# A change to a kernel

A Trainium2 kernel in Tile. Each change is traced through the code before it is run; then its result is given, and at the end why.

## The inputs

From the reference program:

~~~python
D_MODEL = 1024
BATCH = 1
SEQ = 256
DEPTH = 2
NSA_HEADS = 8
NSA_KV_HEADS = 2
NSA_GROUP = NSA_HEADS // NSA_KV_HEADS
NSA_HEAD_DIM = 64
CMP_BLOCK = 32
CMP_STRIDE = 16
CMP_HIDDEN = 128
SLC_BLOCK = 64
N_SELECTED = 16
WINDOW = 512
Q_BLOCK = 128
GDN_HEADS = 4
GDN_HEAD_DIM = 128
GDN_CHUNK = 64
CONV_WIDTH = 4
D_FF = 2816
PLE_DIM = 256
ROPE_THETA = 10000.0
EPS = 1e-6
FORCE_SCORE = 1e6
NEG_INF = -1e30
NSA_WIDTH = NSA_HEADS * NSA_HEAD_DIM
NSA_KV_WIDTH = NSA_KV_HEADS * NSA_HEAD_DIM
GDN_WIDTH = GDN_HEADS * GDN_HEAD_DIM
D_MIX = NSA_WIDTH + GDN_WIDTH
IN_SIZES = (NSA_WIDTH, NSA_KV_WIDTH, NSA_KV_WIDTH, NSA_KV_WIDTH, NSA_KV_WIDTH,
            NSA_KV_WIDTH, NSA_KV_WIDTH, 3 * NSA_HEADS, 3 * GDN_WIDTH, GDN_WIDTH,
            GDN_HEADS, GDN_HEADS)
D_IN = sum(IN_SIZES)
kernel_name = 'hybrid_nsa_gdn_macaron_ple'
~~~

The reference program's inputs, by name, type and shape:

~~~text
x: float32 [1, 256, 1024]
p: float32 [2, 1, 256, 256]
ffn1_norm: float32 [2, 1024]
ffn1_w1: float32 [2, 1024, 2816]
ffn1_w3: float32 [2, 1024, 2816]
ffn1_w2: float32 [2, 2816, 1024]
mix_norm: float32 [2, 1024]
w_in: float32 [2, 1024, 3360]
cmp_pe_k: float32 [2, 32, 64]
cmp_pe_v: float32 [2, 32, 64]
cmp_k_w1: float32 [2, 2048, 128]
cmp_k_w2: float32 [2, 128, 64]
cmp_v_w1: float32 [2, 2048, 128]
cmp_v_w2: float32 [2, 128, 64]
gdn_conv: float32 [2, 4, 1536]
gdn_a_log: float32 [2, 4]
gdn_dt_bias: float32 [2, 4]
gdn_norm: float32 [2, 128]
w_out: float32 [2, 1024, 1024]
ffn2_norm: float32 [2, 1024]
ffn2_w1: float32 [2, 1024, 2816]
ffn2_w3: float32 [2, 1024, 2816]
ffn2_w2: float32 [2, 2816, 1024]
ple_norm: float32 [2, 1024]
ple_gate: float32 [2, 1024, 1024]
ple_proj: float32 [2, 256, 1024]
final_norm: float32 [1024]
~~~

## The kernel

This version passes the check below.

~~~python
import math
from contextlib import ExitStack
import numpy as np
import concourse.bass as bass
import concourse.tile as tile
from concourse import mybir
from concourse._compat import with_exitstack
F32 = mybir.dt.float32
F32R = mybir.dt.float32r
BF = mybir.dt.bfloat16
AF = mybir.ActivationFunctionType
OP = mybir.AluOpType
AX = mybir.AxisListType
PSUM = bass.MemoryType.PSUM
L = 2
D = 1024
S = 256
NT = 2
FF = 2816
NCH = FF // 256
NKD = FF // 128
EPS = 1e-6
NEG = -1e30
NCMP = 15
UNIT = 2048
HALF_UNIT = 1024
C_CUM, C_SUF, C_LEV = 0, 128, 256
C_IDC = C_LEV + 6 * 64
C_INC = C_IDC + 64
C_COS = C_INC + 128
C_SIN = C_COS + 128
C_TRI = C_SIN + 128
C_CM = C_TRI + 128
C_VAL = C_CM + 32
C_KV = C_VAL + 2
C_END = C_KV + 8
S_CONV = 0
S_GN = S_CONV + 48
S_PE = S_GN + 1
S_W2 = S_PE + 32
S_ALOG = S_W2 + 128
S_DT = S_ALOG + 4
S_END = S_DT + 4
def constants():
    c = np.zeros((128, C_END), np.float32)
    a = np.arange(128)
    r, q = a[:, None], a[None, :]
    c[:, C_CUM:C_CUM + 128] = r <= q
    c[:, C_SUF:C_SUF + 128] = r > q
    j, i = a[:, None] % 64, np.arange(64)[None, :]
    for n in range(6):
        b = 1 << n
        c[:, C_LEV + n * 64:C_LEV + (n + 1) * 64] = \
            (j // (2 * b) == i // (2 * b)) & ((i // b) % 2 == 1) & ((j // b) % 2 == 0)
    c[:, C_IDC:C_IDC + 64] = i == j
    c[:, C_INC:C_INC + 128] = np.where(q >= r, 0.0, NEG)
    inv = (np.float32(1.0) / (np.float32(10000.0) ** (np.arange(0, 64, 2, dtype=np.float32) / np.float32(64))))
    ang = np.arange(S, dtype=np.float32)[:, None] * inv.astype(np.float32)[None, :]
    cos = np.cos(np.concatenate([ang, ang], -1)).astype(np.float32)
    sin = np.sin(np.concatenate([-ang, ang], -1)).astype(np.float32)
    c[:, C_COS:C_COS + 128] = cos.reshape(2, 128, 64).transpose(1, 0, 2).reshape(128, 128)
    c[:, C_SIN:C_SIN + 128] = sin.reshape(2, 128, 64).transpose(1, 0, 2).reshape(128, 128)
    c[:, C_TRI:C_TRI + 128] = np.where(q <= r, 0.0, NEG)
    for t in range(NT):
        end = np.arange(16) * 16 + 31 + 1000 * (np.arange(16) == NCMP)
        c[:, C_CM + t * 16:C_CM + (t + 1) * 16] = np.where(end[None, :] <= (a + 128 * t)[:, None], 0.0, NEG)
        c[:, C_VAL + t] = (a + 128 * t) >= 31
    c[:, C_KV:C_KV + 8] = a[:, None] // 16 == np.arange(8)[None, :]
    return c
def w_in_columns():
    q0, kc, vc, ks, vs, kw, vw, gn, qkv, zg, a_in, b_in = np.cumsum(
        [0, 512, 128, 128, 128, 128, 128, 128, 24, 1536, 512, 4]).tolist()
    rng = lambda s, n: np.arange(s, s + n)
    qp = np.concatenate([rng(q0 + 64 * (kv * 4 + i), 64) for i in range(4) for kv in range(2)])
    return np.concatenate([
        rng(a_in, 4), rng(b_in, 4), rng(gn, 24), rng(kc, 128), rng(vc, 128),
        rng(qkv + 512, 512), rng(ks, 128), rng(kw, 128), rng(vs, 128), rng(vw, 128),
        qp, rng(qkv, 512), rng(qkv + 1024, 512), rng(zg, 512)])
def w_out_rows():
    rng = lambda s, n: np.arange(s, s + n)
    return np.concatenate([rng(64 * (kv * 4 + i), 64) for i in range(4) for kv in range(2)] + [rng(512, 512)])
def lay_out(i):
    f = {k: np.asarray(v) for k, v in i.items()}
    o = {}
    o["x"] = f["x"].reshape(NT, 128, D)
    o["pT"] = f["p"].reshape(L, S, 2, 128).transpose(0, 3, 2, 1).reshape(L, 128, 2 * S)
    kt = lambda w: w.reshape(w.shape[0], -1, 128, w.shape[-1])
    for n in (1, 2):
        w13 = np.stack([kt(f[f"ffn{n}_w1"]).reshape(L, 8, 128, NCH, 256),
                        kt(f[f"ffn{n}_w3"]).reshape(L, 8, 128, NCH, 256)], 4)
        w13 = w13.reshape(L, 2, 4, 128, NCH, 512).transpose(0, 4, 1, 3, 2, 5)
        o[f"up{n}"] = w13.reshape(L, NCH * 2, 128, UNIT)
        w2 = kt(f[f"ffn{n}_w2"]).reshape(L, NCH, 2, 128, D).transpose(0, 1, 3, 2, 4)
        o[f"dn{n}"] = w2.reshape(L, NCH, 128, UNIT)
    win = f["w_in"][:, :, w_in_columns()]
    win = win.reshape(L, 2, 4, 128, 3360)
    o["win0"] = win[..., :288].transpose(0, 3, 1, 2, 4).reshape(L, 128, 8 * 288)
    o["win"] = win[..., 288:].reshape(L, 2, 4, 128, 6, 512).transpose(0, 4, 1, 3, 2, 5).reshape(L, 12, 128, UNIT)
    pairs = lambda w: kt(w).reshape(L, -1, 2, 128, D).transpose(0, 1, 3, 2, 4).reshape(L, -1, 128, UNIT)
    o["wout"] = pairs(f["w_out"][:, w_out_rows()])
    o["gate"] = pairs(f["ple_gate"])
    o["proj"] = pairs(f["ple_proj"])
    o["cw1"] = np.stack([f["cmp_k_w1"].reshape(L, 16, 128, 128), f["cmp_v_w1"].reshape(L, 16, 128, 128)], 1) \
        .transpose(0, 1, 3, 2, 4).reshape(L, 2, 128, UNIT)
    gains = np.stack([f[n] for n in ("ffn1_norm", "mix_norm", "ffn2_norm", "ple_norm")], 1)
    gains = gains.reshape(L, 4, 8, 128).transpose(0, 3, 1, 2).reshape(L, 128, 32)
    conv = f["gdn_conv"].reshape(L, 4, 12, 128).transpose(0, 3, 2, 1).reshape(L, 128, 48)
    pe = np.stack([f["cmp_pe_k"], f["cmp_pe_v"]], 1).reshape(L, 2, 16, 128).transpose(0, 3, 1, 2).reshape(L, 128, 32)
    w2 = np.concatenate([f["cmp_k_w2"], f["cmp_v_w2"]], -1)
    row = lambda v: np.broadcast_to(v[:, None, :], (L, 128, 4))
    o["first"] = np.concatenate([np.eye(128, dtype=np.float32), gains[0], gains[1]], -1)
    o["small"] = np.concatenate([conv, f["gdn_norm"][:, :, None], pe, w2,
                                 row(f["gdn_a_log"]), row(f["gdn_dt_bias"])], -1)
    o["fin"] = f["final_norm"].reshape(1, D)
    o["cst"] = constants()
    return {k: np.ascontiguousarray(v, dtype=np.float32) for k, v in o.items()}
class Stream:
    def __init__(self, k, units, ahead):
        self.k, self.units, self.ahead = k, units, ahead
        self.issued, self.taken, self.ready = 0, 0, []
    def issue(self, step=HALF_UNIT):
        ap, cols = self.units[self.issued]
        self.issued += 1
        k, nc = self.k, self.k.nc
        raw = k.tile("raw", [128, UNIT])
        if step == HALF_UNIT:
            nc.sync.dma_start(raw[:, :cols], ap)
        parts = []
        for a in range(0, cols, HALF_UNIT):
            e = min(cols - a, HALF_UNIT)
            if step < HALF_UNIT:
                nc.sync.dma_start(raw[:, a:a + e], ap[:, a:a + e])
            hi, lo = k.tile("hi", [128, HALF_UNIT], F32R), k.tile("lo", [128, HALF_UNIT], F32R)
            for s in range(0, e, step):
                f = min(e, s + step)
                nc.scalar.activation(hi[:, s:f], raw[:, a + s:a + f], AF.Copy)
                nc.vector.tensor_tensor(lo[:, s:f], raw[:, a + s:a + f], hi[:, s:f].bitcast(F32), op=OP.subtract)
            parts.append((hi, lo))
        self.ready.append(lambda c, n: [p[:, c % HALF_UNIT:c % HALF_UNIT + n] for p in parts[c // HALF_UNIT]])
    def next(self):
        while self.issued < len(self.units) and self.issued <= self.taken + self.ahead:
            self.issue()
        self.taken += 1
        return self.ready.pop(0)
class Kern:
    TAGS = dict(raw=(3, 8192), hi=(5, 4096), lo=(5, 4096), xT=(4, 4096), g=(6, 4096), g2=(8, 2048), n=(8, 4096),
                n2=(2, 2048), z=(3, 4096), z0=(1, 2304), m2=(3, 2048), mn=(3, 2048), junk=(1, 1024), ab=(3, 1024))
    pe = 0.0
    ORDER = ("gv", "kv", "q", "gq")
    BANKS = dict(A=2, G=2, N=4)
    def __init__(self, ctx, tc, a, out, stages, dbg=None):
        self.tc, self.nc, self.a, self.out = tc, tc.nc, a, out
        self.dbg = dbg or {}
        pool = lambda name, **kw: ctx.enter_context(tc.tile_pool(name=name, bufs=1, **kw))
        self.cp, self.tp = pool("c"), pool("t")
        self.ps = pool("ps", space=PSUM)
        self.to_come = list(stages)
        self.start(stages)
        for s in stages:
            if s[0] in ("ffn", "mixer", "ple"):
                self.to_come.pop(0)
                getattr(self, s[0])(*s[1:])
    def tile(self, tag, shape, dt=F32, name=None):
        bufs, size = self.TAGS[tag]
        assert int(np.prod(shape[1:])) * (2 if dt == BF else 4) <= size, (tag, shape)
        return self.tp.tile(shape, dt, tag=tag, bufs=bufs, name=name or tag)
    def tiny(self, cols, name, bufs=2):
        return self.tp.tile([128, cols], F32, tag=name, bufs=bufs, name=name)
    def bank(self, tag, shape):
        return self.ps.tile(shape, F32, tag=tag, bufs=self.BANKS[tag], name="b" + tag)
    def start(self, stages):
        nc, a = self.nc, self.a
        self.first = self.cp.tile([128, 128 + 32 * L], F32, name="first")
        nc.sync.dma_start(self.first, a["first"])
        self.ident = self.first[:, :128]
        self.mhalf = self.cp.tile([128, 8], F32, name="mhalf")
        nc.vector.memset(self.mhalf, -0.5)
        nc.scalar.activation(self.tile("junk", [128, 8], F32), self.mhalf, AF.Silu)
        self.x = [self.cp.tile([128, D], F32, name=f"x{t}") for t in range(NT)]
        self.w = Stream(self, self.units(stages), 3)
        for t in range(NT):
            nc.sync.dma_start(self.x[t], a["x"][t])
            for h in range(2):
                self.advance(t, h, False)
            if stages[0][0] == "ffn":
                self.w.issue(512)
        for t in range(NT):
            for h in range(2):
                r = self.rms(t, h)
            self.coming[1].append(r)
        self.c = None
    def constants(self):
        if self.c is not None:
            return
        nc, a = self.nc, self.a
        self.c = self.cp.tile([128, C_END], F32, name="cst")
        nc.sync.dma_start(self.c, a["cst"])
        self.sm = self.cp.tile([128, L, S_END], F32, name="small")
        nc.sync.dma_start(self.sm, a["small"].rearrange("l p c -> p l c"))
        self.ones = self.cp.tile([128, 1], F32, name="ones")
        nc.gpsimd.memset(self.ones, 1.0)
        self.half = self.cp.tile([128, NT, 4], F32, name="half")
        nc.gpsimd.memset(self.half, 0.5)
        self.idb = self.cp.tile([128, 128], BF, name="idb")
        nc.gpsimd.tensor_copy(self.idb, self.ident)
        self.mask = self.cp.tile([128, 128], BF, name="mask")
        nc.gpsimd.tensor_copy(self.mask, self.c[:, C_TRI:C_TRI + 128])
        self.maskc = self.cp.tile([128, NT, 16], BF, name="maskc")
        nc.gpsimd.tensor_copy(self.maskc.rearrange("p t n -> p (t n)"), self.c[:, C_CM:C_CM + 32])
    def units(self, stages):
        a = self.a
        units = []
        for s in stages:
            if s[0] == "ffn":
                _, l, n = s
                units += [(a[f"up{n}"][l, u], UNIT) for u in range(2 * NCH)]
                units += [(a[f"dn{n}"][l, u], UNIT) for u in range(NCH)]
            elif s[0] == "mixer":
                l = s[1]
                units += [(a["win"][l, u], UNIT) for u in range(2)]
                units += [(a["win0"][l][:, u * 288:min(8, u + 3) * 288], min(3, 8 - u) * 288) for u in (0, 3, 6)]
                for name in self.ORDER + ("zg",):
                    c = 2 * ("gk", "kv", "q", "gq", "gv", "zg").index(name)
                    units += [(a["win"][l, u], UNIT) for u in (c, c + 1)]
                units += [(a["wout"][l, u], UNIT) for u in range(4)]
            elif s[0] == "ple":
                l = s[1]
                units += [(a["proj"][l, 0], UNIT)]
                units += [(a["gate"][l, u], UNIT) for u in range(4)]
        return units
    def took(self, out, passes):
        self.pe += max(64, int(np.prod(out.shape[1:]))) * passes / (2400.0 if out.shape[0] > 64 else 4800.0)
    def mm(self, out, lhsT, rhs, start=True, stop=True, part=False):
        self.nc.tensor.matmul(out, lhsT, rhs, start=start, stop=stop, skip_group_check=part)
        self.took(out, 4 if lhsT.dtype == F32 else 1)
    def tr(self, out, x, n=128):
        self.nc.tensor.transpose(out, x, self.ident[:n, :n])
        self.took(out, 2)
    def mm3(self, out, xh, xl, wh, wl, first, last, part=False):
        self.mm(out, xh, wh, first, False, part)
        self.mm(out, xh, wl, False, False, part)
        self.mm(out, xl, wh, False, last, part)
    def rms(self, t, h):
        nc = self.nc
        junk = self.tile("junk", [128, 512], BF)
        if h == 0:
            self.ss = self.tiny(2, f"ss{t}")
        nc.scalar.activation(junk, self.x[t][:, h * 512:(h + 1) * 512], AF.Square, scale=D ** -0.5,
                             accum_out=self.ss[:, h:h + 1])
        if h == 0:
            return
        r = self.tiny(1, f"r{t}")
        nc.gpsimd.tensor_scalar(r, self.ss[:, 0:1], self.ss[:, 1:2], EPS, op0=OP.add, op1=OP.add)
        nc.gpsimd.tensor_tensor(r, r, self.mhalf[:, :1], op=OP.pow)
        return r
    def parts(self, tags, n):
        hi, lo = [[self.tile(tag, [128, 4, S], F32R) for tag in tags] for _ in range(2)]
        return hi, lo, lambda k, t: tuple(p[k // 4][:, k % 4, t * 128:(t + 1) * 128] for p in (hi, lo))
    def advance(self, t, h, rms=True):
        nc = self.nc
        kind, *of = self.to_come[0]
        if kind in ("final", "dump"):
            return getattr(self, kind)(t, h)
        if t == 0 and h == 0:
            n = dict(ffn=2 * (of[-1] - 1), mixer=1, ple=3)[kind]
            self.gain = self.first[:, 128 + 32 * of[0] + 8 * n:136 + 32 * of[0] + 8 * n]
            self.coming = self.parts(["n" if kind == "ple" else "xT"] * 2, 8), []
        (hi, lo, _), rs = self.coming
        cs = slice(t * 128, (t + 1) * 128)
        b = self.bank("G", [128, 4, 128])
        for i in range(4):
            k = h * 4 + i
            self.tr(b[:, i, :], self.x[t][:, k * 128:(k + 1) * 128])
        for i in range(4):
            g = self.gain[:, h * 4 + i:h * 4 + i + 1]
            nc.scalar.activation(hi[h][:, i, cs], b[:, i, :], AF.Copy, scale=g)
            nc.vector.scalar_tensor_tensor(lo[h][:, i, cs], b[:, i, :], g, hi[h][:, i, cs].bitcast(F32),
                                           op0=OP.mult, op1=OP.subtract)
        if rms:
            r = self.rms(t, h)
            if h:
                rs.append(r)
    def arrived(self):
        (_, _, get), rs = self.coming
        return get, rs
    def rows(self, xT, cols, tmajor, bs, kt=4):
        us = [self.w.next() for _ in range(0, 8, kt)]
        bs += [self.bank("A", [128, 512]) for _ in range(NT)]
        order = [(t, k) for t in range(NT) for k in range(8)] if tmajor else \
            [(t, k) for h in range(0, 8, kt) for t in range(NT) for k in range(h, min(8, h + kt))]
        for t, k in order:
            self.mm3(bs[t][:, :cols], *xT(k, t), *us[k // kt]((k % kt) * cols, cols), k == 0, k == 7)
            yield 0.0
    def pairs(self, xT, nu, tail, ready=None):
        bs = {}
        def mm(t, h, k, u):
            if (t, h) not in bs:
                bs[t, h] = self.bank("N", [128, 512])
            self.mm3(bs[t, h], *xT(k, t), *u((k % 2) * D + h * 512, 512), k == 0, k == 2 * nu - 1)
        for i in range(nu - tail):
            u = self.w.next()
            for t in range(NT):
                for k in (2 * i, 2 * i + 1):
                    for h in range(2):
                        mm(t, h, k, u)
                        yield 0.0
        us = [(i, self.w.next()) for i in range(nu - tail, nu)]
        if ready:
            yield from ready()
        for t in range(NT):
            for h in range(2):
                for i, u in us:
                    for k in (2 * i, 2 * i + 1):
                        mm(t, h, k, u)
                yield t, h, bs[t, h]
    def ffn(self, l, n):
        nc = self.nc
        xT, r = self.arrived()
        hh, hl, hT = self.parts("gggnnz", NKD)
        for c in range(NCH):
            if c == 1:
                self.constants()
            bs = []
            for _ in self.rows(xT, 512, True, bs):
                pass
            for t in range(NT):
                s = self.tile("m2", [128, 256])
                nc.scalar.activation(s, bs[t][:, :256], AF.Silu, scale=r[t])
                h = self.tile("m2", [128, 256])
                nc.vector.scalar_tensor_tensor(h, bs[t][:, 256:], r[t], s, op0=OP.mult, op1=OP.mult)
                b = self.bank("G", [128, 2, 128])
                for i in range(2):
                    self.tr(b[:, i, :], h[:, i * 128:(i + 1) * 128])
                k = (2 * c) % 4
                o = (slice(None), slice(k, k + 2), slice(t * 128, (t + 1) * 128))
                nc.scalar.activation(hh[c // 2][o], b, AF.Copy)
                nc.vector.tensor_tensor(hl[c // 2][o], b, hh[c // 2][o].bitcast(F32), op=OP.subtract)
        for t, h, b in filter(bool, self.pairs(hT, NCH, 2)):
            xs = self.x[t][:, h * 512:(h + 1) * 512]
            nc.vector.scalar_tensor_tensor(xs, b, 0.5, xs, op0=OP.mult, op1=OP.add)
            self.advance(t, h)
    def ple(self, l):
        nc = self.nc
        praw = self.tile("m2", [128, 2, S])
        nc.scalar.dma_start(praw, self.a["pT"][l].rearrange("p (k t) -> p k t", k=2))
        ph, pl = self.tile("n2", [128, 2, S], F32R), self.tile("n2", [128, 2, S], F32R)
        nc.scalar.activation(ph, praw, AF.Copy)
        nc.vector.tensor_tensor(pl, praw, ph.bitcast(F32), op=OP.subtract)
        pp = [self.tile("n", [128, D]) for _ in range(NT)]
        pT = lambda k, t: (ph[:, k, t * 128:(t + 1) * 128], pl[:, k, t * 128:(t + 1) * 128])
        for t, h, b in filter(bool, self.pairs(pT, 1, 1)):
            nc.scalar.activation(pp[t][:, h * 512:(h + 1) * 512], b, AF.Copy)
        xT, r = self.arrived()
        hr = [self.tiny(1, f"hr{t}") for t in range(NT)]
        for t in range(NT):
            nc.gpsimd.tensor_scalar(hr[t], r[t], 0.5, None, op0=OP.mult)
        for t, h, b in filter(bool, self.pairs(xT, 4, 2)):
            g = self.tile("m2", [128, 512])
            nc.scalar.activation(g, b, AF.Tanh, scale=hr[t])
            cs = slice(h * 512, (h + 1) * 512)
            nc.vector.scalar_tensor_tensor(g, g, 1.0, pp[t][:, cs], op0=OP.add, op1=OP.mult)
            nc.vector.scalar_tensor_tensor(self.x[t][:, cs], g, 0.5, self.x[t][:, cs], op0=OP.mult, op1=OP.add)
            self.advance(t, h)
    def final(self, t, h):
        nc = self.nc
        cs = slice(h * 512, (h + 1) * 512)
        if t == 0 and h == 0:
            self.fin = self.tile("g", [128, D])
            nc.scalar.dma_start(self.fin, self.a["fin"].to_broadcast([128, D]))
        if h == 0:
            self.y = self.tile("g", [128, D])
            nc.gpsimd.tensor_tensor(self.y[:, cs], self.x[t][:, cs], self.fin[:, cs], op=OP.mult)
            return
        ss, r = self.tiny(1, f"ss{t}"), self.tiny(1, f"r{t}")
        nc.scalar.activation(self.tile("g", [128, D], BF), self.x[t], AF.Square, scale=D ** -0.5, accum_out=ss)
        nc.gpsimd.tensor_scalar(ss, ss, EPS, None, op0=OP.add)
        nc.gpsimd.tensor_tensor(r, ss, self.mhalf[:, :1], op=OP.pow)
        nc.scalar.activation(self.y[:, :512], self.y[:, :512], AF.Copy, scale=r)
        nc.scalar.dma_start(self.out[t][:, :512], self.y[:, :512])
        nc.vector.scalar_tensor_tensor(self.y[:, cs], self.x[t][:, cs], r, self.fin[:, cs], op0=OP.mult, op1=OP.mult)
        nc.sync.dma_start(self.out[t][:, cs], self.y[:, cs])
    def dump(self, t, h):
        if h:
            self.nc.sync.dma_start(self.out[t], self.x[t])
    def weave(self, *streams):
        now, live = 0.0, [[g, 0.0] for g in streams]
        while live:
            s = next((s for s in live if s[1] <= now), None)
            if s is None:
                now = min(s[1] for s in live)
                continue
            self.pe = 0.0
            try:
                lag = next(s[0])
            except StopIteration:
                live.remove(s)
                continue
            now += self.pe
            s[1] = now + (0.1 if lag is False else lag * self.LAG)
            assert now < 1000
    LAG = 1.4
    RANK = "tavpqkn"
    def mixer(self, l):
        nc = self.nc
        self.l = l
        self.constants()
        xT, rr = self.arrived()
        z, g = {}, {}
        def chunk(name, silu=False, cols=512, kt=4, tmajor=False):
            bs = []
            yield from self.rows(xT, cols, tmajor, bs, kt)
            o = self.tile("z0", [128, NT, 288]) if cols < 512 else self.tile("z", [128, NT, 512], name=name)
            for t, b in enumerate(bs):
                nc.scalar.activation(o[:, t], b[:, :cols], AF.Copy, scale=rr[t])
                if silu:
                    self.silu2(o[:, t])
            z[name] = o
            yield 0.0
        def dense():
            yield from chunk("c", cols=288, kt=3)
            for name in self.ORDER:
                yield from chunk(name)
            yield from chunk("zg", True)
        def until(d, name, lag=0.0):
            while name not in d:
                yield False
            yield lag
        def gates():
            yield from until(z, "c", 1.0)
            yield from self.gates(g, z["c"])
        def keys():
            yield 1.0
            yield from self.conv(g, "k", z["gk"], 4)
            yield from self.gdn_keys(g)
            yield from until(g, "gc", 1.0)
            yield from self.gdn_decays(g)
            yield from self.gdn_inverse(g)
            yield from until(g, "vb", 1.0)
            yield from until(g, "attn")
            yield from self.gdn_scan(g)
            yield from until(z, "zg", 1.0)
            yield from self.gdn_finish(g, z["zg"])
        def queries():
            yield from until(z, "gq", 1.0)
            yield from self.conv(g, "q", z["gq"], 0)
            yield from until(g, "ke", 1.0)
            yield from self.gdn_queries(g)
        def values():
            yield from until(z, "gv", 1.0)
            yield from self.conv(g, "v", z["gv"], 8)
            yield from until(g, "k2")
            yield from self.gdn_values(g)
        def attention():
            cw1 = []
            for i in range(2):
                for h in range(2):
                    c = self.tile("n", [128, 8, 128], name="cw1")
                    nc.sync.dma_start(c, self.a["cw1"][l, i][:, h * 1024:(h + 1) * 1024]
                                      .rearrange("p (m j) -> p m j", m=8))
                    cw1.append(c)
            yield from until(z, "c", 1.0)
            yield from self.compress(g, z["c"], cw1)
            yield from until(z, "kv", 1.0)
            yield from self.nsa_prepare(g, "nk", lambda t: z["kv"][:, t, :256], 4, "n2")
            yield from until(z, "q", 1.0)
            yield from self.nsa_prepare(g, "nq", lambda t: z["q"][:, t], 8, "n")
            yield from self.nsa(g, z["kv"])
        def project():
            yield from until(g, "nsa", 1.0)
            oT = lambda k, t: g["nsa"](k, t) if k < 4 else g["gdn"](k - 4, t)
            for got in self.pairs(oT, 4, 2, lambda: until(g, "gdn", 1.0)):
                if not isinstance(got, tuple):
                    yield got
                    continue
                t, h, b = got
                xs = self.x[t][:, h * 512:(h + 1) * 512]
                nc.vector.tensor_tensor(xs, b, xs, op=OP.add)
                self.advance(t, h)
                yield 0.0
        for _ in chunk("gk", tmajor=True):
            pass
        streams = dict(k=keys(), t=gates(), q=queries(), v=values(), a=attention(), n=dense(), p=project())
        self.weave(*[streams[c] for c in self.RANK])
    def sigmoid(self, out, x):
        nc = self.nc
        nc.scalar.activation(out, x, AF.Exp, scale=-1.0)
        nc.vector.tensor_scalar(out, out, 1.0, None, op0=OP.add)
        nc.vector.reciprocal(out, out)
    def t8(self, name):
        return self.tp.tile([128, NT, 4], F32, tag=name, bufs=1, name=name)
    def gates(self, o, z0):
        nc, l, t8 = self.nc, self.l, self.t8
        sg = self.tp.tile([128, NT, 28], F32, tag="sg", bufs=1, name="sg")
        x, e, w, p = t8("gx"), t8("ge"), t8("gw"), t8("gp")
        dt = self.sm[:, l, None, S_DT:S_DT + 4].to_broadcast([128, NT, 4])
        nc.vector.tensor_tensor(x, z0[:, :, 0:4], dt, op=OP.add)
        nc.vector.tensor_scalar(w, x, -1.0, None, op0=OP.mult)
        nc.vector.tensor_tensor(w, w, x, op=OP.min)
        nc.scalar.activation(e, w, AF.Exp)
        self.sigmoid(sg, z0[:, :, 4:32])
        nc.vector.tensor_scalar(w, e, 2.0, None, op0=OP.add)
        nc.vector.reciprocal(w, w)
        nc.vector.tensor_tensor(e, e, w, op=OP.mult)
        nc.vector.tensor_tensor(w, e, e, op=OP.mult)
        nc.vector.tensor_scalar(p, w, 1.0 / 17, None, op0=OP.mult)
        for n in range(15, 1, -2):
            nc.vector.scalar_tensor_tensor(p, p, 1.0 / n, w, op0=OP.add, op1=OP.mult)
        nc.vector.scalar_tensor_tensor(p, p, 1.0, e, op0=OP.add, op1=OP.mult)
        nc.vector.tensor_scalar(x, x, 0.0, None, op0=OP.max)
        nc.vector.scalar_tensor_tensor(p, p, 2.0, x, op0=OP.mult, op1=OP.add)
        ea = self.tp.tile([128, 4], F32, tag="ea", bufs=1, name="ea")
        nc.scalar.activation(ea, self.sm[:, l, S_ALOG:S_ALOG + 4], AF.Exp)
        ld = t8("ld")
        nc.vector.scalar_tensor_tensor(ld, p, -1.0, ea[:, None, :].to_broadcast([128, NT, 4]),
                                       op0=OP.mult, op1=OP.mult)
        b = self.bank("G", [128, 2, NT, 4])
        yield 5.0
        self.mm(b[:, 0], self.c[:, C_CUM:C_CUM + 128], ld)
        self.mm(b[:, 1], self.c[:, C_SUF:C_SUF + 128], ld)
        gc = self.tp.tile([128, 2, NT, 4], F32, tag="gc", bufs=1, name="gc")
        nc.vector.tensor_copy(gc, b)
        ge = t8("gce")
        nc.scalar.activation(ge, gc[:, 1], AF.Exp)
        o.update(beta=sg[:, :, 0:4], g=sg[:, :, 4:28], gc=gc[:, 0], ekd=ge[:, 0])
        yield 0.5
    def rope(self, z, t, nh):
        nc = self.nc
        o, u = (self.tile("mn", [128, nh, 64]) for _ in range(2))
        tab = lambda c, n: self.c[:, None, c + 64 * t:c + 64 * t + n].to_broadcast([128, nh, n])
        nc.vector.tensor_tensor(o, z, tab(C_COS, 64), op=OP.mult)
        for h in (0, 32):
            nc.gpsimd.tensor_tensor(u[:, :, h:h + 32], z[:, :, 32 - h:64 - h], tab(C_SIN + h, 32), op=OP.mult)
        nc.vector.tensor_tensor(o, o, u, op=OP.add)
        return o
    def compress(self, g, z0, cw1):
        nc, l = self.nc, self.l
        head = lambda t, c: z0[:, t, c:c + 128].rearrange("p (h d) -> p h d", h=2)
        kc = [self.rope(head(t, 32), t, 2) for t in range(NT)]
        vc = [head(t, 160) for t in range(NT)]
        kcm = [self.tp.tile([128, 2, 16], F32R, tag=f"kcm{i}", bufs=1, name=f"kcm{i}") for i in range(2)]
        vcm = self.tp.tile([128, 8, 64], F32, tag="vcm", bufs=1, name="vcm")
        blks = []
        yield 2.0
        for i, src in enumerate((kc, vc)):
            b = self.bank("N", [128, 2, 128])
            for kv in range(2):
                for t in range(NT):
                    for par in range(2):
                        self.mm(b[par * 64:par * 64 + 64, kv, t * 64:t * 64 + 64], src[t][:, kv, :],
                                self.ident[:, par::2])
            xs = self.tile("mn", [128, 2, 128])
            nc.scalar.activation(xs, b, AF.Copy)
            blk = self.tile("mn", [128, 16, 2, 16])
            nc.gpsimd.memset(blk, 0.0)
            pe = self.sm[:, l, S_PE + 16 * i:S_PE + 16 * i + 16]
            for kv in range(2):
                win = bass.AP(tensor=xs.tensor, offset=xs[:, kv, :].offset,
                              ap=[list(xs.ap[0]), [1, 16], [8, NCMP]])
                nc.vector.tensor_tensor(blk[:, :, kv, :NCMP], win, pe[:, :, None].to_broadcast([128, 16, NCMP]),
                                        op=OP.add)
            blks.append(blk)
            yield 0.0 if i == 0 else 2.0
        hb = self.bank("N", [64, 128])
        for m in range(16):
            for i in range(2):
                self.mm(hb[32 * i:32 * i + 32], blks[i][:, m].rearrange("p k n -> p (k n)"),
                        cw1[i * 2 + m // 8][:, m % 8, :], m == 0, m == 15)
            if m % 4 == 3:
                yield 0.0 if m < 15 else 2.0
        h = self.tile("mn", [64, 128])
        self.sigmoid(h, hb)
        nc.vector.tensor_tensor(h, h, hb, op=OP.mult)
        b = self.bank("N", [128, 2, 2, 16])
        self.tr(b.rearrange("p i k n -> p (i k n)"), h, 64)
        hT = self.tile("mn", [128, 2, 2, 16])
        nc.scalar.activation(hT, b, AF.Copy)
        yield 0.6
        w2 = [self.sm[:, l, S_W2 + 64 * i:S_W2 + 64 * i + 64] for i in range(2)]
        kb = self.bank("N", [128, NCMP])
        vb = self.bank("N", [128, 64])
        for kv in range(2):
            self.mm(kb[kv * 64:kv * 64 + 64], w2[0], hT[:, 0, kv, :NCMP])
        hv = self.tile("mn", [128, 4, 2, 16])
        nc.gpsimd.tensor_copy(hv, hT[:, 1:2].to_broadcast([128, 4, 2, 16]))
        self.mm(vb, hv.rearrange("p r k n -> p (r k n)"), w2[1])
        for p in range(2):
            nc.gpsimd.memset(kcm[p].rearrange("p a n -> p (a n)").bitcast(F32), 0.0)
        for kv, R in enumerate(self.HALF):
            hi, lo = (p[R, kv, :NCMP] for p in kcm)
            nc.vector.tensor_copy(hi, kb[R])
            nc.vector.tensor_tensor(lo, kb[R], hi.bitcast(F32), op=OP.subtract)
        nc.vector.tensor_tensor(vcm, vb[:, None, :].to_broadcast([128, 8, 64]),
                                self.c[:, C_KV:C_KV + 8, None].to_broadcast([128, 8, 64]), op=OP.mult)
        g.update(kcm=kcm, vcm=vcm)
        yield 0.5
    def silu2(self, y):
        u = self.tile("m2", [128, 512])
        self.nc.scalar.activation(u, y, AF.Tanh, scale=0.5)
        self.nc.vector.scalar_tensor_tensor(y, u, 1.0, y, op0=OP.add, op1=OP.mult)
    def conv(self, g, name, z, f0):
        nc, l = self.nc, self.l
        y = self.tile("g", [128, 4, S], name="y")
        for f2 in range(2):
            b = self.bank("G", [128, 2, S])
            for i in range(2):
                for t in range(NT):
                    f = f2 * 2 + i
                    self.tr(b[:, i, t * 128:(t + 1) * 128], z[:, t, f * 128:(f + 1) * 128])
            yield 0.3
            for i in range(2):
                f = f2 * 2 + i
                w = lambda s: self.sm[:, l, S_CONV + (f0 + f) * 4 + 3 - s:S_CONV + (f0 + f) * 4 + 4 - s]
                nc.scalar.activation(y[:, f], b[:, i], AF.Copy, scale=w(0))
                for s in range(1, 4):
                    nc.vector.scalar_tensor_tensor(y[:, f, s:], b[:, i, :S - s], w(s), y[:, f, s:],
                                                   op0=OP.mult, op1=OP.add)
            self.silu2(y[:, f2 * 2:f2 * 2 + 2].rearrange("p f s -> p (f s)"))
        yield 5.0
        g[name + "T"] = y
    HALF = (slice(0, 64), slice(64, 128))
    def products(self, name, g, t):
        b = self.bank("G", [128, 4, 128])
        cs = slice(t * 128, (t + 1) * 128)
        for h in range(4):
            self.mm(b[:, h], g["kT"][:, h, cs], g[name][:, h, cs])
        return b
    def gdn_rows(self, g, name, t):
        b = self.bank("G", [128, 4, 128])
        for h in range(4):
            self.tr(b[:, h], g[name][:, h, t * 128:(t + 1) * 128])
        return b
    def squares(self, ss, src):
        for h in range(4):
            junk = self.tile("junk", [128, 128], BF)
            self.nc.scalar.activation(junk, src[:, h], AF.Square, accum_out=ss[:, h:h + 1])
    def gdn_keys(self, g):
        nc = self.nc
        g["kd"] = self.tile("g2", [128, 4, 128], name="kd")
        k2 = self.t8("k2")
        for t in range(NT):
            b = self.gdn_rows(g, "kT", t)
            yield 0.3
            if t == 0:
                nc.vector.tensor_copy(g["kd"], b)
            self.squares(k2[:, t], b)
        nc.vector.tensor_scalar(k2, k2, 4 * EPS, None, op0=OP.add)
        g["k2"] = k2
        yield 2.5
    def gdn_decays(self, g):
        nc, t8, HALF = self.nc, self.t8, self.HALF
        gc = g["gc"]
        c, kds = t8("c"), self.tiny(4, "kds")
        nc.vector.reciprocal(c, g["k2"])
        nc.vector.tensor_tensor(c, c, g["beta"], op=OP.mult)
        nc.vector.tensor_tensor(kds, c[:, 0], g["ekd"], op=OP.mult)
        eg = self.tile("g2", [128, 4, 128], name="eg")
        dc = self.tile("g", [128, NT, 4, 128], name="dc")
        inc = self.c[:, C_INC:C_INC + 128]
        for t in range(NT):
            b = self.bank("G", [128, 4, 128])
            for h in range(4):
                self.tr(b[:, h, :], gc[:, t, h:h + 1].to_broadcast([128, 128]))
            yield 0.3
            for h in range(4):
                nc.vector.scalar_tensor_tensor(dc[:, t, h], b[:, h], gc[:, t, h:h + 1], inc,
                                               op0=OP.subtract, op1=OP.add)
            if t:
                nc.scalar.activation(eg, b, AF.Exp)
            nc.scalar.activation(dc[:, t], dc[:, t], AF.Exp)
            nc.gpsimd.tensor_tensor(dc[:, t], dc[:, t], c[:, t, :, None].to_broadcast([128, 4, 128]), op=OP.mult)
        yield 3.0
        ad, ao = (self.tile("g2", [128, NT, 4, 64], name=n) for n in ("ad", "ao"))
        for t in range(NT):
            b = self.products("kT", g, t)
            for R, I, d in ((HALF[0], HALF[0], ad), (HALF[1], HALF[1], ad), (HALF[0], HALF[1], ao)):
                nc.vector.tensor_tensor(d[R, t], b[R, :, I], dc[R, t, :, I], op=OP.mult)
            yield 0.5 + 1.5 * t
        nc.gpsimd.tensor_tensor(g["kd"], g["kd"], kds[:, :, None].to_broadcast([128, 4, 128]), op=OP.mult)
        g.update(eg=eg, a=ad, ao=ao, dc=dc)
        self.decayed(g, "kT", "ke")
    def decayed(self, g, name, to):
        g[to] = self.tile("g2", [128, 4, 128], name=to)
        self.nc.gpsimd.tensor_tensor(g[to], g[name][:, :, 128:], g["eg"], op=OP.mult)
    def gdn_inverse(self, g):
        nc, HALF = self.nc, self.HALF
        lev = lambda n: self.c[:, None, C_LEV + n * 64:C_LEV + (n + 1) * 64].to_broadcast([128, 4, 64])
        idc = self.c[:, None, C_IDC:C_IDC + 64].to_broadcast([128, 4, 64])
        T, TT, Y = (self.tile("g2", [128, NT, 4, 64], name=n) for n in ("T", "TT", "Y"))
        flat = lambda x: x.rearrange("p h i -> p (h i)")
        def mm(t, lhs, rhs):
            b = self.bank("G", [128, 4, 64])
            for h in range(4):
                for R in HALF:
                    self.mm(b[R, h], lhs[R, h], rhs[R, h])
            return b
        ab = {}
        def level(n, t):
            ab[n, t] = self.tile("ab", [128, 4, 64])
            nc.gpsimd.tensor_tensor(ab[n, t], g["a"][:, t], lev(n), op=OP.mult)
        for t in range(NT):
            level(0, t)
            nc.vector.tensor_tensor(TT[:, t], idc, ab[0, t], op=OP.subtract)
            nc.vector.transpose(flat(T[:, t]), flat(TT[:, t]))
            level(1, t)
        for n in range(1, 6):
            for t in range(NT):
                nc.scalar.activation(Y[:, t], mm(t, ab[n, t], T[:, t]), AF.Copy)
                if n < 5:
                    level(n + 1, t)
                yield 0.5 * t
            for t in range(NT):
                if n < 5:
                    b = mm(t, TT[:, t], Y[:, t])
                    nc.vector.tensor_tensor(T[:, t], T[:, t], b, op=OP.subtract)
                    nc.vector.transpose(flat(TT[:, t]), flat(T[:, t]))
                else:
                    b = mm(t, Y[:, t], TT[:, t])
                    nc.vector.tensor_tensor(TT[:, t], TT[:, t], b, op=OP.subtract)
                yield 0.9 * t
        g["TT"] = TT
    def gdn_queries(self, g):
        nc = self.nc
        attn = self.tile("g", [128, NT, 4, 128], name="attn")
        for t in range(NT):
            b = self.products("qT", g, t)
            nc.vector.tensor_tensor(attn[:, t], b, g["dc"][:, t], op=OP.mult)
            yield 0.5
        self.decayed(g, "qT", "qe")
        q2, r = self.t8("q2"), self.t8("rqs")
        for t in range(NT):
            b = self.gdn_rows(g, "qT", t)
            yield 0.3
            self.squares(q2[:, t], b)
        nc.gpsimd.tensor_scalar(q2, q2, 4 * EPS, None, op0=OP.add)
        nc.gpsimd.tensor_tensor(r, q2, self.mhalf.rearrange("p (t h) -> p t h", t=NT), op=OP.pow)
        nc.gpsimd.tensor_scalar(r, r, 128.0 ** -0.5, None, op0=OP.mult)
        g.update(attn=attn, rqs=r)
        yield 0.5
    def gdn_values(self, g):
        nc = self.nc
        vb = self.tile("g", [128, NT, 4, 128], name="vb")
        norm = self.t8("kn")
        nc.gpsimd.tensor_tensor(norm, g["k2"], self.half, op=OP.pow)
        nc.gpsimd.tensor_scalar(norm, norm, 0.5, None, op0=OP.mult)
        for t in range(NT):
            b = self.gdn_rows(g, "vT", t)
            yield 0.3
            nc.vector.tensor_tensor(vb[:, t], b, norm[:, t, :, None].to_broadcast([128, 4, 128]), op=OP.mult)
        g["vb"] = vb
        yield 0.5
    def gdn_scan(self, g):
        nc = self.nc
        v, o = g["vb"], self.tile("g", [128, NT, 4, 128], name="o")
        bank = lambda: self.bank("G", [128, 4, 128])
        A, B = self.HALF
        for t in range(NT):
            if t:
                b = bank()
                for h in range(4):
                    self.mm(b[:, h], g["ke"][:, h], st[:, h])
                nc.vector.tensor_tensor(v[:, t], v[:, t], b, op=OP.subtract)
                yield 1.0
            y = self.tile("g2", [128, 4, 128], name="y")
            for R in (A, B):
                if R is B:
                    b = bank()
                    for h in range(4):
                        self.mm(b[B, h], g["ao"][A, t, h], y[A, h])
                    nc.vector.tensor_tensor(v[B, t], v[B, t], b[B], op=OP.subtract)
                    yield 1.0
                b = bank()
                for h in range(4):
                    self.mm(b[R, h], g["TT"][R, t, h], v[R, t, h])
                nc.scalar.activation(y[R], b[R], AF.Copy)
                yield 0.9
            if t == 0:
                b = bank()
                for h in range(4):
                    self.mm(b[:, h], g["kd"][:, h], y[:, h])
                st = self.tile("g2", [128, 4, 128], name="st")
                nc.vector.tensor_copy(st, b)
                yield 0.0
            b = bank()
            for h in range(4):
                if t:
                    self.mm(b[:, h], g["qe"][:, h], st[:, h], True, False)
                self.mm(b[:, h], g["attn"][:, t, h], y[:, h], not t, True)
            nc.scalar.activation(o[:, t], b, AF.Copy)
            yield 0.8
        g["o"] = o
    def gdn_finish(self, g, szg):
        nc, l, os = self.nc, self.l, g["o"]
        oh, ol, get = self.parts("g", 4)
        for t in range(NT):
            o = os[:, t]
            ss, f = self.tiny(4, "oss"), self.tiny(4, "of")
            rqs = g["rqs"][:, t]
            for h in range(4):
                junk = self.tile("junk", [128, 128], BF)
                nc.scalar.activation(junk, o[:, h], AF.Square, scale=rqs[:, h:h + 1], accum_out=ss[:, h:h + 1])
            nc.gpsimd.tensor_scalar(f, ss, 1.0 / 128, EPS, op0=OP.mult, op1=OP.add)
            nc.gpsimd.tensor_tensor(f, f, self.mhalf[:, :4], op=OP.pow)
            nc.vector.scalar_tensor_tensor(f, f, 0.5, rqs, op0=OP.mult, op1=OP.mult)
            og = self.tile("m2", [128, 4, 128])
            for h in range(4):
                nc.vector.scalar_tensor_tensor(og[:, h], o[:, h], f[:, h:h + 1], szg[:, t, h * 128:(h + 1) * 128],
                                               op0=OP.mult, op1=OP.mult)
            b = self.bank("G", [128, 4, 128])
            for h in range(4):
                self.tr(b[:, h], og[:, h])
            yield 0.5
            gn = self.sm[:, l, S_GN:S_GN + 1]
            ts = slice(t * 128, (t + 1) * 128)
            nc.scalar.activation(oh[0][:, :, ts], b, AF.Copy, scale=gn)
            nc.vector.scalar_tensor_tensor(ol[0][:, :, ts], b, gn, oh[0][:, :, ts].bitcast(F32),
                                           op0=OP.mult, op1=OP.subtract)
        g["gdn"] = get
    def nsa_prepare(self, g, name, z, nh, tag):
        nc = self.nc
        nf = nh // 2
        hi, lo = (self.tile(tag, [128, nf, S], F32R) for _ in range(2))
        for t in range(NT):
            src = self.rope(z(t).rearrange("p (h d) -> p h d", h=nh), t, nh)
            yield 2.0
            b = self.bank("N", [128, nf, 128])
            for f in range(nf):
                self.tr(b[:, f], src[:, 2 * f:2 * f + 2].rearrange("p h d -> p (h d)"))
            ts = slice(t * 128, (t + 1) * 128)
            nc.scalar.activation(hi[:, :, ts], b, AF.Copy)
            nc.vector.tensor_tensor(lo[:, :, ts], b, hi[:, :, ts].bitcast(F32), op=OP.subtract)
        g[name] = hi, lo
        yield 1.0
    def nsa(self, g, z4):
        nc, HALF = self.nc, self.HALF
        q, k, kcm, vcm = (g[n] for n in ("nq", "nk", "kcm", "vcm"))
        nh, nl, get = self.parts("n", 4)
        G = lambda t: g["g"][:, t].rearrange("p (h b) -> p h b", b=3)
        cols = lambda t: slice(t * 128, (t + 1) * 128)
        oT, ps = {}, {}
        def scores(out, t, R, i, keys):
            for n, (a, b) in enumerate(((0, 0), (0, 1), (1, 0))):
                self.mm(out, q[a][R, i, cols(t)], keys(b), False, n == 2, True)
        def compressed(t):
            pc = self.tp.tile([128, 4, 2, 16], F32, tag="pc", bufs=2, name="pc")
            cs = self.bank("N", [128, 4, 2, 16])
            self.mm(cs.rearrange("p i k n -> p (i k) n"), self.idb, self.maskc[:, t, None, :].to_broadcast([128, 8, 16]), True, False, True)
            for i in range(4):
                scores(cs[:, i], t, slice(0, 128), i, lambda b: kcm[b])
            m8 = self.tiny(8, "m8").rearrange("p (i k) -> p i k", k=2)
            nc.vector.tensor_reduce(m8, cs, axis=AX.X, op=OP.max)
            nc.vector.tensor_tensor(pc, cs, m8[:, :, :, None].to_broadcast([128, 4, 2, 16]), op=OP.subtract)
            nc.scalar.activation(pc, pc, AF.Exp, scale=0.125)
            s8 = self.tiny(8, "s8").rearrange("p (i k) -> p i k", k=2)
            nc.vector.tensor_reduce(s8, pc[:, :, :, :NCMP], axis=AX.X, op=OP.add)
            nc.vector.reciprocal(s8, s8)
            nc.vector.scalar_tensor_tensor(s8, s8, self.c[:, C_VAL + t:C_VAL + t + 1],
                                           G(t)[:, :, 0].rearrange("p (k i) -> p i k", k=2), op0=OP.mult, op1=OP.mult)
            nc.vector.tensor_tensor(pc, pc, s8[:, :, :, None].to_broadcast([128, 4, 2, 16]), op=OP.mult)
            yield 0.2
            return pc
        def opened(t, pc):
            b = self.bank("N", [128, 128])
            self.tr(b, pc.rearrange("p i k n -> p (i k n)"))
            pT = self.tile("mn", [128, 128], name="pcT")
            nc.scalar.activation(pT, b, AF.Copy)
            yield 0.5
            oT[t] = self.bank("N", [128, 4, 128])
            for i in range(4):
                self.mm(oT[t][:, i], vcm[:, 2 * i:2 * i + 2].rearrange("p k d -> p (k d)"), pT, not i, False, True)
            yield 0.0
        def softmax(t, a):
            nk = t + 1
            nb = 2 // nk
            ps[t, a] = []
            for kv, R in enumerate(HALF):
                p = self.tile("n", [128, 2, 2, nk * 128], name="p")
                ps[t, a].append(p)
                mx, sm = (self.tp.tile([128, 2, 2], F32, tag=n, bufs=4, name=n) for n in ("mx", "smx"))
                for i in range(0, 2, nb):
                    sc = self.bank("N", [128, nb, 2, nk * 128])
                    self.mm(sc[:, :, :, t * 128:t * 128 + 128].rearrange("p j b k -> p (j b) k"), self.idb,
                            self.mask[:, None, :].to_broadcast([128, 2 * nb, 128]), True, False, True)
                    for j in range(nb):
                        scores(sc[:, j], t, R, a * 2 + i + j, lambda b: k[b][R, :, :nk * 128])
                    s = slice(i, i + nb)
                    nc.vector.tensor_reduce(mx[:, s], sc, axis=AX.X, op=OP.max)
                    nc.vector.tensor_scalar(mx[:, s], mx[:, s], -0.125, None, op0=OP.mult)
                    for j in range(nb):
                        for br in range(2):
                            nc.scalar.activation(p[:, i + j, br], sc[:, j, br], AF.Exp, scale=0.125,
                                                 bias=mx[:, i + j, br:br + 1], accum_out=sm[:, i + j, br:br + 1])
                    yield 0.6
                nc.vector.reciprocal(sm, sm)
                nc.vector.tensor_tensor(sm, sm, G(t)[:, kv * 4 + a * 2:kv * 4 + a * 2 + 2, 1:], op=OP.mult)
                for i in range(2):
                    for br in range(2):
                        nc.vector.tensor_scalar(p[:, i, br], p[:, i, br], sm[:, i, br:br + 1], None, op0=OP.mult)
        def values(t, a):
            for br in range(2):
                for kt in range(t + 1):
                    b = self.bank("N", [128, 2, 2, 128])
                    for kv in range(2):
                        for i in range(2):
                            self.tr(b[:, kv, i], ps[t, a][kv][:, i, br, cols(kt)])
                    pT = self.tile("mn", [128, 2, 2, 128], name="pT")
                    nc.scalar.activation(pT, b, AF.Copy)
                    yield 0.7
                    for kv, R in enumerate(HALF):
                        c = 256 + br * 128 + kv * 64
                        self.mm(oT[t][R, a * 2:a * 2 + 2], z4[:, kt, c:c + 64], pT[:, kv], False, (br, kt) == (1, t), True)
                    yield 0.0
        def closed(t):
            nc.scalar.activation(nh[0][:, :, cols(t)], oT[t], AF.Copy)
            nc.vector.tensor_tensor(nl[0][:, :, cols(t)], oT[t], nh[0][:, :, cols(t)].bitcast(F32), op=OP.subtract)
            yield 0.5
        pc = yield from compressed(0)
        yield from softmax(0, 0)
        yield from opened(0, pc)
        yield from softmax(0, 1)
        yield from values(0, 0)
        pc = yield from compressed(1)
        yield from softmax(1, 0)
        yield from values(0, 1)
        yield from closed(0)
        yield from opened(1, pc)
        yield from softmax(1, 1)
        yield from values(1, 0)
        yield from values(1, 1)
        yield from closed(1)
        g["nsa"] = get
@with_exitstack
def body(ctx, tc, a, out, stages, dbg=None):
    Kern(ctx, tc, a, out, stages, dbg)
STAGES = [s for l in range(L) for s in (("ffn", l, 1), ("mixer", l), ("ffn", l, 2), ("ple", l))] + [("final",)]
def kernel(**inputs):
    import concourse.bacc as _bacc
    from concourse.bass_utils import run_bass_kernel_spmd as _run
    arrays = lay_out(inputs)
    nc = _bacc.Bacc("TRN2", target_bir_lowering=False, num_devices=1)
    a = {k: nc.dram_tensor(k, v.shape, F32, kind="ExternalInput").ap() for k, v in arrays.items()}
    out = nc.dram_tensor("out", (NT, 128, D), F32, kind="ExternalOutput").ap()
    with tile.TileContext(nc) as tc:
        body(tc, a, out, STAGES)
    r = _run(nc, [arrays], core_ids=[0])
    return np.asarray(r.results[0]["out"]).reshape(1, S, D)
~~~

## The check

Each version is built for the chip and then run in the instruction-level simulator with its race detector on. The run must end, and the outputs must be finite and agree with the reference within bounds. A version can fail by a data race, a semaphore race, a deadlock, NaN or inf, wrong values, a read of memory that it has not written, or a refusal by the build. The simulator fills memory that was never written with NaN and refuses most reads of bytes that still belong to an earlier tile. Tile gives a tile its slot at its first write; tiles of one tag take their slots in the order in which the code first writes them, while other ready work may be reordered; a deadlock over slots is found when the kernel is built.

## Change 1, to the kernel above

~~~diff
--- before.py
+++ after.py
@@ -143,7 +143,7 @@
         self.taken += 1
         return self.ready.pop(0)
 class Kern:
-    TAGS = dict(raw=(3, 8192), hi=(5, 4096), lo=(5, 4096), xT=(4, 4096), g=(6, 4096), g2=(8, 2048), n=(8, 4096),
+    TAGS = dict(raw=(3, 8192), hi=(5, 4096), lo=(5, 4096), xT=(4, 4096), g=(6, 4096), g2=(7, 2048), n=(8, 4096),
                 n2=(2, 2048), z=(3, 4096), z0=(1, 2304), m2=(3, 2048), mn=(3, 2048), junk=(1, 1024), ab=(3, 1024))
     pe = 0.0
     ORDER = ("gv", "kv", "q", "gq")
~~~

### Trace

1. The diff has one hunk. In `Kern.TAGS`, `g2=(8, 2048)` becomes `g2=(7, 2048)`, so the SBUF tag `g2` has seven slots of 2048 bytes per partition instead of eight. Other tags, PSUM banks, shapes and indices are unchanged, and space falls by 2 KiB per partition.

2. Users of `g2`: `kd` in `gdn_keys`; `eg`, `ad`, `ao` in `gdn_decays`; `ke` and `qe` through `decayed`; `T`, `TT`, `Y` in `gdn_inverse`; `y` (twice) and `st` in `gdn_scan`. That is twelve tiles per mixer. Each is 4\*128\*4 = 2048 bytes or 2\*4\*64\*4 = 2048 bytes, so the size assertion in `tile` still holds.

3. Order of first writes in layer 0. `nc.vector.tensor_copy(g["kd"], b)` is first. `nc.scalar.activation(eg, b, AF.Exp)` at t=1 is second. The `products` loop writes `d[R, t]`, giving `ad` third and `ao` fourth. `self.decayed(g, "kT", "ke")` writes `ke` fifth. `gdn_inverse` then starts in the same `keys()` stream with no yield in between: `TT[:, t]` is sixth, `nc.vector.transpose(flat(T[:, t]), ...)` writes `T` seventh, and `nc.scalar.activation(Y[:, t], mm(t, ab[n, t], T[:, t]), AF.Copy)` writes `Y` eighth.

4. Could `qe` come earlier and change this order? `queries()` waits with `until(g, "ke", 1.0)`, and `ke` enters `g` at the end of `gdn_decays`. The first yield after that comes after the first write of `Y` at n=1, t=0. So `qe` is written after `Y`, whatever the weave does.

5. With seven slots, `Y` needs one of the first seven tiles released. Last accesses:
 - `kd`: `self.mm(b[:, h], g["kd"][:, h], y[:, h])` in the scan, which needs the finished `TT`.
 - `eg`: the `qe` product, `g["eg"]` in `decayed(g, "qT", "qe")`.
 - `ad`: `level(5, t)`, issued at n=4.
 - `ao`: the scan at t=1, R=B.
 - `ke`: the scan at t=1, `g["ke"][:, h]`.
 - `TT`: the scan at t=1.
 - `T`: the matmul at n=5.

6. Can `eg` free itself early? Its last reader writes `qe`, a later tile of the same tag. `qe` takes its slot after `Y` in first-write order, and even out of order it would need a slot while `eg` is still held. So `eg` gives no way out.

7. Can `ad` free itself early by running the `level` instructions ahead? They read `g["a"]` and write `ab`, which has three slots. The order is (0,0), (1,0), (0,1), (1,1), (2,0), (2,1), (3,0). The n=1 matmuls can read `ab` into a G bank without `Y` having a slot, so a few levels may advance. But (3,0) is the seventh `ab` tile and needs the fourth, (1,1), released; that reader, the n=1, t=1 matmul, needs the second G bank at most. (3,1) needs (2,0) released, and its reader multiplies by `T` after `nc.vector.tensor_tensor(T[:, t], T[:, t], b, op=OP.subtract)`, whose `b` is `mm(t, TT[:, t], Y[:, t])`. That needs `Y` written. So `level(5, t)` cannot be reached, and `ad` stays held.

8. `T` and `TT` depend on the same updates and therefore on `Y`; `kd`, `ao` and `ke` are read only in the scan, after `g["TT"] = TT`. All seven releases thus lie behind the first write of `Y`, and that write lies behind one of those releases. The cycle is closed.

9. Does the count agree with the passing version? With eight slots `Y` takes the eighth. `qe`, ninth, waits for `ad`, `T` or `Y`, which finish inside the inverse without needing `qe`; `y` and `st` follow into later releases. So eight suffices and is exactly the number held at once when `Y` first appears.

10. Weighing: the sole fault is the slot cycle at the first write of `Y` in the first mixer. It holds on every schedule because the dependencies are by data and by slot, not by timing. No race or wrong value is reached before it. The forecast is a deadlock over `g2` slots, found when the kernel is built.

Verdict before the run: it deadlocks (chance of passing: 2 in 100).

### Result

The version deadlocked.

~~~text
DeadlockException: Deadlock detected!
Tile Y_2211 (needed by I-2233, InstActivation from kernel.py::707) is waiting for a slot of tag 'g2' of pool 't' (bufs=7); all of that tag's slots are held by TT_2210, T_2209, ad_2167, ao_2168, eg_2037, kd_1909, ke_2207.
Tile bG_2258 (needed by I-2259, InstMatmult from kernel.py::237) is waiting for a slot of tag 'G' of pool 'ps' (bufs=2); all of that tag's slots are held by bG_2224, bG_2245.
Tile ab_2342 (needed by I-2343, InstTensorTensor from kernel.py::699) is waiting for a slot of tag 'ab' (without tag= or offset=, a tile's tag is its name) of pool 't' (bufs=3); all of that tag's slots are held by ab_2234, ab_2255, ab_2330.
Tile hi_3373 (needed by I-3375, InstActivation from kernel.py::136) is waiting for a slot of tag 'hi' (without tag= or offset=, a tile's tag is its name) of pool 't' (bufs=5); all of that tag's slots are held by hi_2683, hi_2687, hi_3331, hi_3335, hi_3369.
Tile raw_3557 (needed by I-3558, InstDMACopy from kernel.py::127) is waiting for a slot of tag 'raw' (without tag= or offset=, a tile's tag is its name) of pool 't' (bufs=3); all of that tag's slots are held by raw_3367, raw_3401, raw_3411.
If the tiles on a line above must be live at the same time, raise bufs= for their tag or give some of them another tag.
  line 942, in kernel: with tile.TileContext(nc) as tc:
~~~

## Trying a fix

Steps 3 to 8 found this: `Y_2211` is the eighth `g2` tile, and `bufs=7` are held by `TT_2210`, `T_2209`, `ad_2167`, `ao_2168`, `eg_2037`, `kd_1909`, `ke_2207`. One must live elsewhere; `eg` fits `m2`, whose mixer users are brief.

~~~diff
--- before.py
+++ after.py
@@ -654,5 +654,5 @@
         nc.vector.tensor_tensor(c, c, g["beta"], op=OP.mult)
         nc.vector.tensor_tensor(kds, c[:, 0], g["ekd"], op=OP.mult)
-        eg = self.tile("g2", [128, 4, 128], name="eg")
+        eg = self.tile("m2", [128, 4, 128], name="eg")
         dc = self.tile("g", [128, NT, 4, 128], name="dc")
         inc = self.c[:, C_INC:C_INC + 128]
~~~

With `eg` in `m2`, `Y` takes the seventh `g2` slot. `qe` can wait for `ad`, `T` or `Y`, whose last uses need no `qe`. In the scan `kd`, `ao`, `ke`, `TT`, `qe`, `y` and `st` make exactly seven. While `eg` lives, `m2` keeps two slots for the `silu2` temporaries, each of which releases alone. The size is 2048 bytes and no space is added. A hidden ordering cycle is the small remaining risk. Chance of passing: 92 in 100.

The patched version passed the check.

The run confirms that `eg` in `m2` removes the slot cycle and that nothing it hid fails; the patched version was not run on a chip. The count of "exactly seven" in the scan is one too high for tiles held at once: `nc.vector.tensor_copy(st, b)` comes after the matmuls that read `kd` for the last time, so `kd` need not be held when `st` is first written. This cures the fault for the check and keeps `g2=(7, 2048)`. It gives up one of the three `m2` slots while `eg` lives, hence some room to overlap `silu2` temporaries. `ke` in `m2` would, by the same count, also free a slot, untried.

## Why change 1 failed

The rule is this: a tile takes its slot at its first write, tiles of one tag are first written in code order, and a slot frees after a tile's last access. It comes from how Tile hands out slots.

Before the change an eighth `g2` slot protected the inverse: `Y` could be written at once, and the inverse then freed slots for `qe`, `y` and `st`.

On a chip. The build stops while the instructions are being ordered, so no program exists and nothing reaches a chip.

The trace in hindsight. Steps 3 to 8 decided it. Step 6 holds as long as `eg` shares a tag with `qe`, and that shared tag is what the patched version takes away.

Step 8 has one false phrase: `kd`, `ao` and `ke` "are read only in the scan". `kd` is also read earlier, in `gdn_decays`, by `nc.gpsimd.tensor_tensor(g["kd"], g["kd"], ...)`. Its last read is still in the scan, so the cycle stands.

The result bears out step 7: the `level` calls advanced to a wait at ab_2342, by the code's order likely level (3, 1), with three `ab` tiles held and both `G` banks taken. Recounted and correct: twelve `g2` tiles per mixer in the traced version, 2048 bytes each, and eight needed at once when `Y` first appears. The patched version has eleven in `g2`, and seven held there at that point.

To carry over. When a change lowers `bufs` for a tag, list that tag's tiles in first-write order and check, at each first write past the new count, that some earlier tile, among those still holding a slot, has a last access that does not depend on that write or on a later tile of the tag.
